# Attention pipeline: PSUM bank of the value transposes, order of the stages in a step, and the start of the prefetch

A Trainium2 kernel in Tile, reviewed for correctness before it was run.

## The reference

~~~python
import math
import jax, jax.numpy as jnp
from jax import lax
import numpy as np
D_MODEL = 1024
BATCH = 1
SEQ = 2048
DEPTH = 1
HEAD_DIM = 64
HEADS_PER_GROUP = 8
ATTN_GROUPS = ((128, 1), (512, 4), (2048, 16))
N_GROUPS = len(ATTN_GROUPS)
N_ATTN_HEADS = N_GROUPS * HEADS_PER_GROUP
ATTN_WIDTH = HEADS_PER_GROUP * HEAD_DIM
QKV_WIDTH = N_GROUPS * 3 * ATTN_WIDTH
BLOCK = 128
POOL_WINDOWS = (2, 4, 8, 16)
POOL_GROUPS = len(POOL_WINDOWS)
POOL_WIDTH = D_MODEL // 2
PGW = POOL_WIDTH // POOL_GROUPS
NUM_BUCKETS = 32
MAX_DISTANCE = 2048
EPS = 1e-6
SPLIT_SIZES = (QKV_WIDTH, ATTN_WIDTH, POOL_WIDTH, POOL_WIDTH, D_MODEL, D_MODEL)
SPLIT_POINTS = (QKV_WIDTH,
                QKV_WIDTH + ATTN_WIDTH,
                QKV_WIDTH + ATTN_WIDTH + POOL_WIDTH,
                QKV_WIDTH + ATTN_WIDTH + 2 * POOL_WIDTH,
                QKV_WIDTH + ATTN_WIDTH + 2 * POOL_WIDTH + D_MODEL)
IN_WIDTH = QKV_WIDTH + ATTN_WIDTH + 2 * POOL_WIDTH + 2 * D_MODEL
kernel_name = "hybrid_dilated_attn_pool_gated_block"
def rmsnorm(x, g):
    xf = x.astype(jnp.float32)
    y = xf * lax.rsqrt(jnp.mean(xf * xf, axis=-1, keepdims=True) + EPS)
    return (y * g.astype(jnp.float32)).astype(x.dtype)
def t5_bucket(n):
    max_exact = NUM_BUCKETS // 2
    nf = jnp.maximum(n, 1).astype(jnp.float32)
    large = max_exact + (jnp.log(nf / max_exact) / math.log(MAX_DISTANCE / max_exact)
                         * (NUM_BUCKETS - max_exact)).astype(jnp.int32)
    large = jnp.minimum(large, NUM_BUCKETS - 1)
    return jnp.where(n < max_exact, n, large)
def to_sub(t, dil):
    B, S = t.shape[:2]
    L = S // dil
    t = t.reshape((B, L, dil) + t.shape[2:])
    t = jnp.moveaxis(t, 2, 1)
    return t.reshape((B * dil, L) + t.shape[3:])
def from_sub(t, B, dil):
    L = t.shape[1]
    t = t.reshape((B, dil, L) + t.shape[2:])
    t = jnp.moveaxis(t, 1, 2)
    return t.reshape((B, L * dil) + t.shape[3:])
def dilated_window_attention(q, k, v, dil, n_back, bias_g):
    B, S, H, Dh = q.shape
    L = S // dil
    nb = -(-L // BLOCK)
    pad = nb * BLOCK - L
    Bd = B * dil
    def sub(t):
        return jnp.pad(to_sub(t, dil), ((0, 0), (0, pad), (0, 0), (0, 0)))
    def band(t):
        tp = jnp.pad(t, ((0, 0), (BLOCK, 0), (0, 0), (0, 0)))
        prev = tp[:, :-BLOCK].reshape(Bd, nb, BLOCK, H, Dh)
        cur = t.reshape(Bd, nb, BLOCK, H, Dh)
        return jnp.concatenate([prev, cur], axis=2)
    qb = sub(q).reshape(Bd, nb, BLOCK, H, Dh)
    kb = band(sub(k))
    vb = band(sub(v))
    i = jnp.arange(BLOCK)[:, None]
    j = jnp.arange(2 * BLOCK)[None, :]
    dist = BLOCK + i - j
    band_ok = (dist >= 0) & (dist <= n_back)
    key_ok = (jnp.arange(nb)[:, None, None] * BLOCK - BLOCK + j[None]) >= 0
    mask = band_ok[None] & key_ok
    bucket = t5_bucket(jnp.clip(dist, 0, n_back) * dil)
    bias = jnp.transpose(bias_g[bucket].astype(jnp.float32), (2, 0, 1))
    logits = jnp.einsum('znqhd,znkhd->znhqk', qb, kb).astype(jnp.float32) * (HEAD_DIM ** -0.5)
    logits = jnp.where(mask[None, :, None], logits + bias[None, None], -jnp.inf)
    m = jnp.max(logits, axis=-1, keepdims=True)
    p = jnp.exp(logits - m)
    denom = jnp.sum(p, axis=-1)
    o = jnp.einsum('znhqk,znkhd->znqhd', p.astype(vb.dtype), vb).astype(jnp.float32)
    o = o / jnp.moveaxis(denom, 2, 3)[..., None]
    lse = jnp.moveaxis(m[..., 0] + jnp.log(denom), 2, 3)
    o = o.reshape(Bd, nb * BLOCK, H, Dh)[:, :L]
    lse = lse.reshape(Bd, nb * BLOCK, H)[:, :L]
    return from_sub(o, B, dil), from_sub(lse, B, dil)
def multiscale_pool(u):
    B, S, C = u.shape
    uf = u.astype(jnp.float32)
    csp = jnp.pad(jnp.cumsum(uf, axis=1), ((0, 0), (1, 0), (0, 0)))
    t = jnp.arange(S)
    outs = []
    for g, win in enumerate(POOL_WINDOWS):
        cg = csp[:, :, g * PGW:(g + 1) * PGW]
        lo = jnp.maximum(t + 1 - win, 0)
        s = cg[:, 1:] - cg[:, lo]
        cnt = jnp.minimum(t + 1, win).astype(jnp.float32)
        outs.append(s / cnt[None, :, None])
    return jnp.concatenate(outs, axis=-1) - uf
def setup_inputs(seed: int = 0) -> dict:
    key = jax.random.key(seed)
    ks = jax.random.split(key, 14)
    f32 = jnp.float32
    nrm = lambda k, shape, s: (jax.random.normal(k, shape, f32) * s).astype(f32)
    return {
        "x": nrm(ks[0], (BATCH, SEQ, D_MODEL), 1.0),
        "c": nrm(ks[1], (BATCH, D_MODEL), 1.0),
        "norm_g": 1.0 + nrm(ks[2], (DEPTH, D_MODEL), 0.05),
        "w_ada": nrm(ks[3], (DEPTH, D_MODEL, 3 * D_MODEL), 0.5 * D_MODEL ** -0.5),
        "b_ada": nrm(ks[4], (DEPTH, 3 * D_MODEL), 0.01),
        "w_in": nrm(ks[5], (DEPTH, D_MODEL, IN_WIDTH), D_MODEL ** -0.5),
        "pool_w": nrm(ks[6], (DEPTH, POOL_GROUPS, PGW, PGW), PGW ** -0.5),
        "pool_scale": 1.0 + nrm(ks[7], (DEPTH, POOL_WIDTH), 0.1),
        "w_attn_br": nrm(ks[8], (DEPTH, ATTN_WIDTH, D_MODEL), ATTN_WIDTH ** -0.5),
        "w_pool_br": nrm(ks[9], (DEPTH, POOL_WIDTH, D_MODEL), POOL_WIDTH ** -0.5),
        "w_out": nrm(ks[10], (DEPTH, D_MODEL, D_MODEL), D_MODEL ** -0.5),
        "rel_bias": nrm(ks[11], (NUM_BUCKETS, N_ATTN_HEADS), 0.5),
        "final_g": 1.0 + nrm(ks[12], (D_MODEL,), 0.05),
    }
def reference(x, c, norm_g, w_ada, b_ada, w_in, pool_w, pool_scale, w_attn_br, w_pool_br, w_out, rel_bias, final_g):
    B, S, D = x.shape
    for l in range(DEPTH):
        mod = c @ w_ada[l] + b_ada[l]
        shift, scale, gate = jnp.split(mod, 3, axis=-1)
        h = rmsnorm(x, norm_g[l]) * (1.0 + scale[:, None]) + shift[:, None]
        proj = h @ w_in[l]
        qkv, z_attn, u_pool, z_pool, g_attn, g_pool = jnp.split(proj, SPLIT_POINTS, axis=-1)
        qkv = qkv.reshape(B, S, N_GROUPS, 3, HEADS_PER_GROUP, HEAD_DIM)
        outs, lses = [], []
        for gi, (win, dil) in enumerate(ATTN_GROUPS):
            bias_g = rel_bias[:, gi * HEADS_PER_GROUP:(gi + 1) * HEADS_PER_GROUP]
            o, lse = dilated_window_attention(qkv[:, :, gi, 0], qkv[:, :, gi, 1], qkv[:, :, gi, 2],
                                              dil, win // dil, bias_g)
            outs.append(o)
            lses.append(lse)
        wts = jax.nn.softmax(jnp.stack(lses, axis=0), axis=0)
        attn = jnp.sum(wts[..., None] * jnp.stack(outs, axis=0), axis=0)
        attn = attn.reshape(B, S, ATTN_WIDTH).astype(x.dtype)
        y_attn = (attn * jax.nn.silu(z_attn)) @ w_attn_br[l]
        pooled = multiscale_pool(u_pool).reshape(B, S, POOL_GROUPS, PGW)
        mixed = jnp.einsum('bsgc,gce->bsge', pooled, pool_w[l].astype(jnp.float32))
        mixed = (mixed.reshape(B, S, POOL_WIDTH) * pool_scale[l]).astype(x.dtype)
        y_pool = (mixed * jax.nn.silu(z_pool)) @ w_pool_br[l]
        merged = jax.nn.sigmoid(g_attn) * y_attn + jax.nn.sigmoid(g_pool) * y_pool
        x = x + gate[:, None] * (merged @ w_out[l])
    return rmsnorm(x, final_g)
_drawn_inputs = setup_inputs
def setup_inputs(seed=0):
    import zlib
    import numpy as np
    out = dict(_drawn_inputs(seed))
    spreads = {}
    factors = {'norm_g': 3.259, 'b_ada': 8.0}
    for name, (base, spread) in spreads.items():
        noise = np.random.default_rng([zlib.crc32(name.encode()), seed]).standard_normal(out[name].shape)
        drawn = base * np.exp(spread * noise) if base else spread * noise
        out[name] = __import__('jax').numpy.asarray(drawn.astype(out[name].dtype))
    for name, factor in factors.items():
        out[name] = (out[name] * factor).astype(out[name].dtype)
    return out
~~~

## The kernel before

This version passed the check below.

Parts that the change does not touch are left out, as marked.

~~~python
from contextlib import ExitStack
from itertools import chain, islice
import numpy as np
import concourse.bass as bass
import concourse.tile as tile
from concourse import mybir
from concourse.masks import make_identity
from concourse._compat import with_exitstack
F32 = mybir.dt.float32
F32R = mybir.dt.float32r
AF = mybir.ActivationFunctionType
ALU = mybir.AluOpType
AX = mybir.AxisListType
PSUM = bass.MemoryType.PSUM
DRAM = bass.MemoryType.DRAM
P = 128
S = 2048
D = 1024
HALF = 1024
KC = D // P
NH = 8
EPS = 1e-6
NEG = -1e30
OFF_Z, OFF_U, OFF_ZP, OFF_GA, OFF_GP = 4608, 5120, 5632, 6144, 7168
WINS = (2, 4, 8, 16)
STEP = (1, 4, 8)
NHIST = (1, 4, 8)
GORDER = (1, 2, 0)
PAD = 16
FW = 383
RW = 132
NBIG = 34
# ... lines 33 to 37 left out
def bucket_table():
    bucket = buckets()
    tab = np.zeros((33, 3, FW), np.float32)
    for g in range(3):
        for s in range(FW):
            e = 255 - s
            if 0 <= e <= (128, 128, 256)[g] and (g < 2 or e % 2 == 0):
                tab[bucket[e * STEP[g]], g, s] = 1.0
            else:
# ... lines 47 to 95 left out
def weave(main, n_main, side, n_side, skip=0):
    done = 0
    for i, _ in enumerate(main):
        while i >= skip and done < (i + 1 - skip) * n_side // (n_main - skip):
            done += 1
            next(side, None)
def mixed(main, side):
    for _ in main:
        next(side, None)
        yield
@with_exitstack
def block_kernel(ctx: ExitStack, tc: tile.TileContext, x, cols, b_gate, w_ada, wpk, pool_w, rel_bias, final_g, onehot,
                 cntw, prevs, out):
    nc = tc.nc
    const = ctx.enter_context(tc.tile_pool(name="const", bufs=1))
    big = ctx.enter_context(tc.tile_pool(name="big", bufs=NBIG))
    wp = ctx.enter_context(tc.tile_pool(name="wp", bufs=1))
    att = ctx.enter_context(tc.tile_pool(name="att", bufs=2))
    sm = ctx.enter_context(tc.tile_pool(name="sm", bufs=4))
    dram = ctx.enter_context(tc.tile_pool(name="dram", bufs=1, space=DRAM))
    ps_mm = ctx.enter_context(tc.tile_pool(name="ps_mm", bufs=2, space=PSUM))
    ps_qk = ctx.enter_context(tc.tile_pool(name="ps_qk", bufs=2, space=PSUM))
    ps_t = ctx.enter_context(tc.tile_pool(name="ps_t", bufs=1, space=PSUM))
    ps_o = ctx.enter_context(tc.tile_pool(name="ps_o", bufs=1, space=PSUM))
# ... lines 120 to 127 left out
    def tick(n=1):
        for p in pending_stores:
            p[0] -= n
        freed[:] = [i - 1 for i in freed]
        while freed and freed[0] <= 0:
            freed.pop(0)
            fetch_part()
        while pending_stores and pending_stores[0][0] <= 0:
            _, dst, src = pending_stores.pop(0)
            nc.sync.dma_start(out=dst, in_=src)
    def b4(dtype=F32, name="b", n=HALF):
        cnt[0] += 1
        return big.tile([P, n], dtype, name=f"{name}{cnt[0]}", tag="b")
    def mm():
        return ps_mm.tile([P, HALF], F32, name="mm", tag="mm")
    def tp():
        return ps_t.tile([P, 512], F32, name="tp", tag="tp")
# ... lines 145 to 149 left out
    def fetch_raw():
        i = state["raw"]
        if i < len(order):
            t = wp.tile([P, HALF], F32, name="wraw", tag="wraw", bufs=2)
# ... lines 154 to 156 left out
    def fetch_part(copy=nc.vector.tensor_copy):
# ... lines 158 to 162 left out
        hi = wp.tile([P, 512], F32R, name="whi", tag="whi", bufs=6)
        lo = wp.tile([P, 512], F32R, name="wlo", tag="wlo", bufs=6)
# ... lines 165 to 186 left out
    def mm3(ps, wparts, mparts, csl=slice(0, P), frees=True):
        nk = len(wparts)
        for k in range(nk):
            whi, wlo = wparts[k][0][:, csl], wparts[k][1][:, csl]
            mhi, mlo = mparts[k]
            for j, (w, m) in enumerate(((whi, mhi), (whi, mlo), (wlo, mhi))):
                for n in range(2):
                    nc.tensor.matmul(ps[:, n * 512:(n + 1) * 512], lhsT=w, rhs=m[:, n * 512:(n + 1) * 512],
                                     start=(k == 0 and j == 0), stop=(k == nk - 1 and j == 2))
            if frees and k in (nk // 2 - 1, nk - 1):
                free()
            tick()
            yield
    ident = const.tile([P, P], F32, name="ident")
    make_identity(nc, ident)
    ones = const.tile([P, P], F32, name="ones")
    nc.vector.memset(ones, 1.0)
    col = const.tile([P, 36], F32, name="col")
    nc.sync.dma_start(out=col, in_=cols)
    c_col, ng_col, bsh_col, bsc_col, psc_col = (col[:, a:b] for a, b in ((0, 8), (8, 16), (16, 24), (24, 32), (32, 36)))
    cw = const.tile([P, 4, 16], F32, name="cw")
    prevm = const.tile([P, 2, P], mybir.dt.bfloat16, name="prevm")
    mhalf = const.tile([P, 1], F32, name="mhalf")
# ... lines 210 to 212 left out
    def rstd(ssq, eng=nc.vector):
        ms = sm.tile([P, 1], F32, name="ms")
        eng.tensor_scalar(out=ms, in0=ssq, scalar1=1.0 / D, scalar2=EPS, op0=ALU.mult, op1=ALU.add)
        r = sm.tile([P, 1], F32, name="r")
# ... lines 217 to 222 left out
    def x_norm(xt):
        junk = att.tile([P, D], mybir.dt.bfloat16, name="junk", tag="l", bufs=3)
        ssq = sm.tile([P, 1], F32, name="ssq")
# ... lines 226 to 229 left out
    btab = dram.tile([3, NH, P, 256], F32, name="btab")
    fd = dram.tile([3, NH, FW], F32, name="fd")
    rb = const.tile([33, 24], F32, name="rb")
# ... lines 233 to 251 left out
    def bank(i):
        if i % 4 < 2:
            return ps_qk.tile([P, 512], F32, name="hp", tag="qk")
        return tp() if i % 4 == 2 else ps_o.tile([P, 512], F32, name="ops", tag="ops")
    def transposed_x(tiles, p0, hp_):
        n = len(tiles) * P
        for k in range(KC):
# ... lines 259 to 264 left out
            t = att.tile([P, 512], F32, name="hraw", tag="l", bufs=3)[:, :n]
# ... lines 266 to 268 left out
            (nc.gpsimd if k % 2 else nc.vector).tensor_tensor(out=lo, in0=t, in1=hi.bitcast(F32), op=ALU.subtract)
            yield
    xT = [b4(name="xT") for _ in range(KC)]
    def raw_x(q, k):
# ... lines 273 to 276 left out
    shift_c = const.tile([P, KC], F32, name="shift_c")
    scale_c = const.tile([P, KC], F32, name="scale_c")
    gmul = const.tile([P, KC], F32, name="gmul")
# ... lines 280 to 319 left out
    def next_h(hp_, tiles):
        for p in range(0, 8, 2):
            for i, _ in enumerate(transposed_x(tiles[p:p + 2], p, hp_)):
                if p and p < 6 and i in (3, 4):
                    x_norm(tiles[p + i - 1])
                yield
            if p < 4:
                tiles += [new_x(1, p + 4), new_x(1, p + 5)]
    kh = [[dram.tile([NHIST[g], P, 2, P], F32, name=f"kh{g}_{q}") for q in range(4)] for g in range(3)]
    vh = [[dram.tile([NHIST[g], P, P], F32, name=f"vh{g}_{q}") for q in range(4)] for g in range(3)]
    attn_d = [dram.tile([P, 4, HALF], F32, name=f"attn_d{h}") for h in range(2)]
    rows = [[dram.tile([HALF, 2, RW], F32, name=f"rows{h}_{q}") for q in range(4)] for h in range(2)]
    ucar = const.tile([P, 4, PAD], F32, name="ucar")
    gate_d = dram.tile([P, D], F32, name="gate_d")
    def first_unit(res):
# ... lines 335 to 362 left out
        vp = [ps_qk.tile([P, 512], F32, name="vp", tag="qk") for _ in range(2)]
        dsts = [[kp[:, :512], kp[:, 512:]], [qp[:, :512], qp[:, 512:]], vp]
        def products(k, bs):
            hhi, hlo = hparts[k]
            for b in bs:
                whi, wlo = wts[b][k]
                for j, (w, m) in enumerate(((whi, hhi), (whi, hlo), (wlo, hhi))):
                    for n in range(2):
                        nc.tensor.matmul(dsts[b][n], lhsT=w, rhs=m[:, n * 512:(n + 1) * 512],
                                         start=(k == 0 and j == 0), stop=(k == KC - 1 and j == 2))
        for b in range(4):
            h_chunk(2 * b, nc.gpsimd if 0 < b < 3 else nc.vector)
# ... lines 375 to 380 left out
                ada_columns(b + 1, accs[b + 1])
            products(2 * b, range(2))
            if b == 0:
                ada_columns(b + 1, accs[b + 1])
            products(2 * b, range(2, 3))
            tick()
            products(2 * b + 1, range(3))
            if b % 2:
                for _ in range(3):
                    free()
            tick()
        tick()
        bias_tables()
        nc.sync.dma_start(out=cw, in_=cntw)
        put_k(0, g, 0, kp, res)
        put_q(g, qp, res)
        vT = res["vT"] = b4(name="vT")
        for n in range(2):
            nc.scalar.copy(out=vT.rearrange("p (r n i) -> p n r i", r=4, n=2)[:, n],
                           in_=vp[n].rearrange("p (i r) -> p r i", r=4))
        load_bias(g, 0, res)
    def by_slot(t, g):
        return t if g == 0 else t.rearrange("p (r i) -> p r i", r=STEP[g])
    def put_k(h, g, hp, ps, res):
        nh = NHIST[g]
        khi, klo = b4(F32R, "khi"), b4(F32R, "klo")
        nc.scalar.copy(out=by_slot(khi, g), in_=by_tile(ps, g))
        nc.vector.tensor_tensor(out=by_slot(klo, g), in0=by_tile(ps, g), in1=by_slot(khi, g).bitcast(F32),
                                op=ALU.subtract)
        if h == 0:
            for i, t in enumerate((khi, klo)):
                if g == 1:
                    src = t.rearrange("p (r n i) -> p r n i", r=4, n=2)[:, :, 1, :]
                else:
                    src = t[:, HALF - nh * P:].rearrange("p (t i) -> p t i", i=P)
                store(kh[g][hp][:, :, i, :].rearrange("t p i -> p t i"), src.bitcast(F32))
        res["k"] = khi, klo
    def put_q(g, ps, res):
        qhi, qlo = b4(F32R, "qhi"), b4(F32R, "qlo")
        nc.scalar.activation(out=by_slot(qhi, g), in_=by_tile(ps, g), func=AF.Copy, scale=0.125)
        nc.vector.scalar_tensor_tensor(out=by_slot(qlo, g), in0=by_tile(ps, g), scalar=0.125,
                                       in1=by_slot(qhi, g).bitcast(F32), op0=ALU.mult, op1=ALU.subtract)
        res["q"] = qhi, qlo
    def load_bias(g, hp, res):
        bt = res["bias"] = att.tile([P, 2, 256], F32, name="bias", tag="bias", bufs=2)
        nc.sync.dma_start(out=bt, in_=btab[g, 2 * hp:2 * hp + 2].rearrange("h q k -> q h k"))
    def unit(h, g, hp, hparts, res):
        ps = mm()
        yield from mm3(ps, take("col"), hparts)
        put_k(h, g, hp, ps, res)
        ps = mm()
        yield from mm3(ps, take("col"), hparts)
        put_q(g, ps, res)
        load_bias(g, hp, res)
        ps = mm()
        yield from mm3(ps, take("col"), hparts)
        vT = res["vT"] = b4(name="vT")
        nc.scalar.copy(out=by_slot(vT, g), in_=by_tile(ps, g))
    def attention(h, g, hp, res):
        ks, qs = res["k"], res["q"]
        v = b4(name="v")
        vcur = [v[:, t * P:(t + 1) * P] for t in range(8)]
        bt = res["bias"]
        edge = lambda t: g == 2 or (g == 1 and t < 4) or (g == 0 and t == 0)
        st = [{} for _ in range(8)]
        if g == 0:
            attnT = b4(name="attnT")
        def prefetch(t):
            if t >= 8:
                return
            d = st[t]
            d["prev"] = None
            if h == 1 and edge(t):
                ht = {0: 0, 1: t % 4, 2: t}[g]
                d["kh"] = att.tile([P, 2, 256], F32R, name="khist", tag="khist", bufs=3)
                nc.sync.dma_start(out=d["kh"][:, :, 0:P].bitcast(F32), in_=kh[g][hp][ht])
                k0 = kslot(g, t)
                for i in range(2):
                    nc.sync.dma_start(out=d["kh"][:, i, P:256].bitcast(F32), in_=ks[i][:, k0:k0 + P].bitcast(F32))
                d["prev"] = att.tile([P, P], F32, name="vhist", tag="vhist", bufs=4)
                nc.sync.dma_start(out=d["prev"], in_=vh[g][hp][ht])
            elif not edge(t):
                d["prev"] = vcur[t - (1, 4)[g]]
        def flip(q):
            ps = tp()
            for t in range(4 * q, 4 * q + 4):
                k0 = kslot(g, t)
                nc.tensor.transpose(ps[:, (t % 4) * P:(t % 4) * P + P], res["vT"][:, k0:k0 + P], ident)
            nc.scalar.copy(out=v[:, q * 512:(q + 1) * 512], in_=ps)
            for t in range(4 * q, 4 * q + 4) if h == 0 else ():
                i = t - 8 + NHIST[g]
                if i >= 0 and g < 2:
                    store(vh[g][hp][i], vcur[t])
                elif i >= 0:
                    for j in range(2):
                        store(vh[g][hp][i][1 - j::2], vcur[t][j::2])
        def logits(t):
            d = st[t]
            if g == 0:
                d["row3"] = sm.tile([P, 3, RW], F32, name="row3", tag="row3", bufs=5)
                nc.sync.dma_start(out=d["row3"][:, 0:2, :], in_=rows[h][hp][t * P:(t + 1) * P])
                d["rw"] = d["row3"][:, 2, :]
            else:
                d["rw"] = sm.tile([P, RW], F32, name="row", tag="row", bufs=5)
            nk = d["nk"] = P if h == 0 and edge(t) else 256
            l = d["l"] = att.tile([P, 2, 256], F32, name="l", tag="l", bufs=3)
            rw = d["rw"]
            k0 = kslot(g, t)
            if nk == P:
                keys = [k[:, k0:k0 + P] for k in ks]
            elif not edge(t):
                keys = [k[:, k0 - P:k0 + P] for k in ks]
            else:
                keys = [d["kh"][:, i, :] for i in range(2)]
            qt = [q[:, k0:k0 + P] for q in qs]
            qks = [ps_qk.tile([P, 512], F32, name="qk", tag="qk") for _ in range(2)]
            for j, (qi, ki) in enumerate(((0, 0), (1, 0), (0, 1))):
                for i in range(2):
                    a = slice(64 * i, 64 * i + 64)
                    nc.tensor.matmul(qks[i][:, :nk], lhsT=qt[qi][a], rhs=keys[ki][a], start=(j == 0), stop=(j == 2))
            nm = rw[:, 128:130]
            for i in range(2):
                nc.vector.tensor_tensor_reduce(out=l[:, i, :nk], in0=qks[i][:, :nk], in1=bt[:, i, 256 - nk:],
                                               scale=-1.0, scalar=1e38, op0=ALU.add, op1=ALU.min,
                                               accum_out=nm[:, i:i + 1])
            for i in range(2):
                nc.scalar.activation(out=l[:, i, :nk], in_=l[:, i, :nk], func=AF.Exp, scale=-1.0,
                                     bias=nm[:, i:i + 1], accum_out=rw[:, 130 + i:131 + i])
            if nk == 256:
                prev, cur = l[:, :, 0:P], l[:, :, P:256]
                if g < 2:
                    d["far"] = sm.tile([P, 2], F32, name="far")
                    junk = att.tile([P, P], mybir.dt.bfloat16, name="dot", tag="dot", bufs=1)
                    nc.vector.tensor_tensor(out=cur, in0=cur, in1=prev, op=ALU.add)
                    for i in range(2):
                        nc.vector.tensor_tensor_reduce(out=junk, in0=prev[:, i, :], in1=ident, scale=1.0, scalar=0.0,
                                                       op0=ALU.mult, op1=ALU.add, accum_out=d["far"][:, i:i + 1])
                else:
                    for i in range(2):
                        nc.vector.tensor_tensor(out=cur[:, :, i::2], in0=cur[:, :, i::2], in1=prev[:, :, 1 - i::2],
                                                op=ALU.add)
        def transposed(t):
            d = st[t]
            nk = d["nk"]
            pps = tp()[:, :256].rearrange("p (i q) -> p i q", i=2)
            for i in range(2):
                nc.tensor.transpose(pps[:, i, :], d["l"][:, i, nk - P:nk], ident)
            pT = d["pT"] = att.tile([P, 2, 2, P], F32, name="pT", tag="pT", bufs=2)
            nc.scalar.copy(out=pT[:, 1], in_=pps)
            if nk == 256:
                m = prevm[:, g // 2, :].unsqueeze(1).broadcast_to([P, 2, P])
                nc.gpsimd.tensor_tensor(out=pT[:, 0], in0=pT[:, 1], in1=m, op=ALU.mult)
                nc.gpsimd.tensor_tensor(out=pT[:, 1], in0=pT[:, 1], in1=pT[:, 0], op=ALU.subtract)
                if g < 2:
                    vd = d["vd"] = att.tile([P, P], F32, name="vd", tag="vd", bufs=2)
                    nc.gpsimd.tensor_tensor(out=vd, in0=d["prev"], in1=vcur[t], op=ALU.subtract)
        def output(t):
            d = st[t]
            ops = ps_o.tile([P, 512], F32, name="ops", tag="ops")
            full = d["nk"] == 256
            vs = [(1, vcur[t])] + ([(0, d["prev"])] if full else [])
            for i in range(2):
                hs = slice(i * 64, (i + 1) * 64)
                for b, vv in vs:
                    nc.tensor.matmul(ops[:, hs], lhsT=d["pT"][:, b, i, :], rhs=vv[:, hs], start=(b == 1),
                                     stop=(b == 0 or not full))
            rw = d["rw"]
            if full and g < 2:
                for i in range(2):
                    hs = slice(i * 64, (i + 1) * 64)
                    nc.vector.scalar_tensor_tensor(out=rw[:, hs], in0=d["vd"][:, hs], scalar=d["far"][:, i:i + 1],
                                                   in1=ops[:, hs], op0=ALU.mult, op1=ALU.add)
            else:
                nc.vector.tensor_copy(out=rw[:, 0:P], in_=ops[:, :P])
            if g:
                dst = rows[h][hp][:, g - 1, :]
                if g == 1:
                    n, r = divmod(t, 4)
                    dst = dst[512 * n + r:512 * (n + 1):4, :]
                else:
                    dst = dst[t::8, :]
                store(dst, rw, 2)
                return
            row = d["row3"]
            nm, den = row[:, :, 128:130], row[:, :, 130:132]
            mn = sm.tile([P, 1, 2], F32, name="mn")
            nc.vector.tensor_reduce(out=mn.rearrange("p o h -> p (o h)"), in_=nm.rearrange("p g h -> p h g"),
                                    axis=AX.X, op=ALU.min)
            e = sm.tile([P, 3, 2], F32, name="e")
            nc.vector.tensor_tensor(out=e, in0=mn.broadcast_to([P, 3, 2]), in1=nm, op=ALU.subtract)
            nc.scalar.activation(out=e, in_=e, func=AF.Exp)
            wd = sm.tile([P, 3, 2], F32, name="wd")
            nc.vector.tensor_tensor(out=wd, in0=e, in1=den, op=ALU.mult)
            sd = sm.tile([P, 1, 2], F32, name="sd")
            nc.vector.tensor_reduce(out=sd.rearrange("p o h -> p (o h)"), in_=wd.rearrange("p g h -> p h g"),
                                    axis=AX.X, op=ALU.add)
            nc.vector.reciprocal(out=sd, in_=sd)
            nc.vector.tensor_tensor(out=e, in0=e, in1=sd.broadcast_to([P, 3, 2]), op=ALU.mult)
            ov = row[:, :, 0:P].rearrange("p g (h c) -> p g h c", c=64)
            nc.vector.tensor_tensor(out=ov, in0=ov, in1=e.unsqueeze(3).broadcast_to([P, 3, 2, 64]), op=ALU.mult)
            nc.vector.tensor_tensor(out=row[:, 0, 0:P], in0=row[:, 0, 0:P], in1=row[:, 1, 0:P], op=ALU.add)
            nc.vector.tensor_tensor(out=row[:, 0, 0:P], in0=row[:, 0, 0:P], in1=row[:, 2, 0:P], op=ALU.add)
        def joined(t):
            aps = tp() if t < 7 else ps_o.tile([P, 512], F32, name="ops", tag="ops")
            nc.tensor.transpose(aps[:, :P], st[t]["row3"][:, 0, 0:P], ident)
            nc.scalar.copy(out=attnT[:, t * P:(t + 1) * P], in_=aps[:, :P])
        prefetch(0)
        prefetch(1)
        yield
        for s in range(12):
            if s < 8:
                prefetch(s + 2)
                logits(s)
                yield
            if s < 2:
                flip(s)
                yield
            if 1 <= s < 9:
                transposed(s - 1)
                yield
            if 2 <= s < 10:
                output(s - 2)
                yield
            if g == 0 and 4 <= s:
                joined(s - 4)
                yield
        if g == 0:
            store(attn_d[h][:, hp, :], attnT)
    def sigmoid(ps):
        s = b4(name="sg")
        nc.scalar.activation(out=s, in_=ps, func=AF.Sigmoid)
        return s
    def msplit(m, eng=nc.gpsimd):
        hi, lo = b4(F32R, "mhi"), b4(F32R, "mlo")
        nc.scalar.copy(out=hi, in_=m)
        eng.tensor_tensor(out=lo, in0=m, in1=hi.bitcast(F32), op=ALU.subtract)
        return [(hi[:, j * 512:(j + 1) * 512], lo[:, j * 512:(j + 1) * 512]) for j in range(2)]
    def branch(hparts, gated, merged, mparts=None):
        add = bool(merged)
        if not add:
            merged += [[], []]
        for u in range(4):
            if not add:
                for q in range(2):
                    merged[q].append(b4(name="mg"))
            for j in range(2):
                ps = mm()
                yield from mm3(ps, take("col"), hparts)
                sg = sigmoid(ps)
                if j == 0:
                    wb = take("wide0")
                elif u == 3 and add:
                    for i in range(3):
                        mparts += msplit(merged[0][i])
                ps = mm()
                yield from mm3(ps, wb, gated, slice(j * P, (j + 1) * P), frees=(j == 1))
                msl = slice(j * 512, j * 512 + 512)
                for q in range(2):
                    psl = slice(q * 512, q * 512 + 512)
                    if not add:
                        nc.vector.tensor_tensor(out=merged[q][u][:, msl], in0=ps[:, psl], in1=sg[:, psl], op=ALU.mult)
                    else:
                        nc.vector.tensor_tensor(out=sg[:, psl], in0=ps[:, psl], in1=sg[:, psl], op=ALU.mult)
                        m = merged[q][u][:, msl]
                        (nc.vector if u == 3 else nc.gpsimd).tensor_tensor(out=m, in0=m, in1=sg[:, psl], op=ALU.add)
        if add:
            mparts += msplit(merged[0][3])
    def pool_in(h, hparts, pooled, todo):
        for gi in range(4):
            ps = mm()
            for _ in mm3(ps, take("col"), hparts):
                next(todo[0], None) if todo else None
                yield
            cur = b4(name="u0")
            nc.scalar.copy(out=cur, in_=ps)
            todo[:] = [chain(*todo, pool_sums(h, gi, cur, pooled))]
    def pool_sums(h, gi, u0, pooled):
        pad = ucar[:, gi, :]
        if h == 0:
            pad = sm.tile([P, PAD], F32, name="pad", tag="pad")
            nc.vector.memset(pad, 0.0)
            nc.vector.tensor_copy(out=ucar[:, gi, :], in_=u0[:, HALF - PAD:])
        cur = u0
        d = 1
        while d < WINS[gi]:
            nxt = b4(name="us")
            nc.vector.tensor_tensor(out=nxt[:, d:], in0=cur[:, d:], in1=cur[:, :HALF - d], op=ALU.add)
            nc.vector.tensor_tensor(out=nxt[:, :d], in0=cur[:, :d], in1=pad[:, PAD - d:], op=ALU.add)
            if 2 * d < WINS[gi]:
                npad = sm.tile([P, PAD], F32, name="pad", tag="pad")
                nc.vector.tensor_tensor(out=npad[:, 2 * d - 1:], in0=pad[:, 2 * d - 1:], in1=pad[:, d - 1:PAD - d],
                                        op=ALU.add)
                pad = npad
            cur = nxt
            d *= 2
            yield
        if h == 0:
            nc.vector.tensor_tensor(out=cur[:, :PAD], in0=cur[:, :PAD], in1=cw[:, gi, :], op=ALU.mult)
        nc.vector.scalar_tensor_tensor(out=cur, in0=cur, scalar=1.0 / WINS[gi], in1=u0, op0=ALU.mult, op1=ALU.subtract)
        yield
        phi, plo = b4(F32R, "phi"), b4(F32R, "plo")
        split(phi, plo, cur)
        pooled.append((phi, plo))
        yield
    def pool_weights():
        pw = b4(name="pw", n=512)
        nc.sync.dma_start(out=pw.rearrange("c (g e) -> c g e", e=P), in_=pool_w.rearrange("g c e -> c g e"))
        pwh = b4(F32R, "pwh", 512)
        pwl = b4(F32R, "pwl", 512)
        split(pwh, pwl, pw)
        return pwh, pwl
    def pool_out(hparts, pooled, gated, pwh, pwl, todo):
        for gi in range(4):
            ps = mm()
            for _ in mm3(ps, take("col"), hparts):
                next(todo[0], None)
                yield
            assert len(pooled) > gi
            sg = sigmoid(ps)
# ... lines 700 to 712 left out
    def attn_gate(h, hparts, gated):
        for c in range(4):
            ps = mm()
            yield from mm3(ps, take("col"), hparts)
            sg = sigmoid(ps)
            nc.vector.tensor_tensor(out=sg, in0=ps, in1=sg, op=ALU.mult)
# ... lines 719 to 724 left out
    def gate_rows():
# ... lines 726 to 729 left out
        for k in range(KC + 2):
# ... lines 731 to 733 left out
            if k >= 2:
                ada_add(acc, ts[k - 2], k - 2)
            yield
        for _ in range(4):
            yield
        for n in range(2):
            sl = slice(n * 512, (n + 1) * 512)
            ps = tp()
            nc.tensor.matmul(ps, lhsT=ones, rhs=acc[:, sl], start=True, stop=True)
            nc.vector.tensor_tensor(out=bg[:, sl], in0=ps, in1=bg[:, sl], op=ALU.add)
            yield
        nc.sync.dma_start(out=gate_d, in_=bg)
    def out_half(h, q, mparts, rows_bc):
        gate_bc, fg_bc = rows_bc
        lag = 2 - h * q
        ys, ssqs = [], []
        for p in range(4):
            y = b4(name="y")
            load_x(h, 4 * q + p, y)
            ys.append(y)
            ssqs.append(sm.tile([P, 4], F32, name="ssq4"))
        def finish(n, p, t):
            y = ys[p][:, n * 256:(n + 1) * 256]
            (nc.gpsimd if n < 2 else nc.vector).tensor_tensor(out=y, in0=y, in1=t, op=ALU.add)
            nc.scalar.activation(out=t, in_=y, func=AF.Square, accum_out=ssqs[p][:, n:n + 1])
        def normed(p):
            y = ys[p]
            ssq = sm.tile([P, 1], F32, name="ssq")
            nc.vector.tensor_reduce(out=ssq, in_=ssqs[p], axis=AX.X, op=ALU.add)
            r = rstd(ssq, nc.gpsimd)
            yo = b4(name="yo")
            nc.vector.tensor_tensor(out=yo, in0=y, in1=fg_bc, op=ALU.mult)
            nc.scalar.activation(out=yo, in_=yo, func=AF.Copy, scale=r)
            t0 = h * HALF + (4 * q + p) * P
            store(out[t0:t0 + P, :], yo, 2)
        for n in range(4):
            wo = take("wide0") + take("wide1")
            pst = mm()
            def product(k, p, fresh, last, pos):
                mhi, mlo = (t[:, p * P:(p + 1) * P] for t in mparts[k])
                for i, (st, mv) in enumerate(((mhi, wo[k][0]), (mhi, wo[k][1]), (mlo, wo[k][0]))):
                    nc.tensor.matmul(pst[:, pos:pos + 256], lhsT=st, rhs=mv, start=(fresh and i == 0),
                                     stop=(last and i == 2))
            if n < 3:
                for k in range(KC):
                    for p in range(4):
                        product(k, p, k == 0 and p % 2 == 0, k == KC - 1 and p % 2 == 1, p * 256)
                    if k % 2:
                        free()
                    tick()
                    yield
                t = b4(name="yt").rearrange("p (t c) -> p t c", c=256)
                gn = gate_bc[:, n * 256:(n + 1) * 256].unsqueeze(1).broadcast_to([P, 4, 256])
                nc.vector.tensor_tensor(out=t, in0=pst.rearrange("p (t c) -> p t c", c=256), in1=gn, op=ALU.mult)
                for p in range(4):
                    finish(n, p, t[:, p, :])
            else:
                for p in range(4):
                    if p:
                        pst = mm()
                    for k in range(KC):
                        product(k, p, k == 0, k == KC - 1, 0)
                        if p == 3 and k % 2:
                            free()
                        if k % 4 == 3:
                            tick()
                            yield
                    t = att.tile([P, 256], F32, name="yt", tag="pT", bufs=2)
                    nc.vector.tensor_tensor(out=t, in0=pst[:, :256], in1=gate_bc[:, n * 256:],
                                            op=ALU.mult)
                    finish(n, p, t)
                    if p >= lag:
                        normed(p - lag)
                for p in range(4 - lag, 4):
                    normed(p)
    for h in range(2):
        queue, n_queue = iter(()), 0
        gates = gate_rows() if h == 0 else iter(())
        for hp in range(4):
            for g in GORDER:
                res = {}
                if not (h or hp) and g == GORDER[0]:
                    first_unit(res)
                    start.close()
                    ctx.enter_context(tc.manual_schedule(engines={et.PE, et.SP}))
                    tile_constants()
                else:
                    main = unit(h, g, hp, hparts, res)
                    weave(mixed(main, gates) if hp or g == GORDER[-1] else main, 24, queue, n_queue, 1)
                    run(queue)
                queue = attention(h, g, hp, res)
                n_queue = 28 if g else 36
        pooled, merged, gated = [], [], []
        pwh, pwl = pool_weights()
        todo = []
        weave(pool_in(h, hparts, pooled, todo), 32, queue, n_queue)
        run(queue)
        run(pool_out(hparts, pooled, gated, pwh, pwl, todo))
        run(branch(hparts, gated, merged))
        gated = []
        run(attn_gate(h, hparts, gated))
        m0 = []
        run(branch(hparts, gated, merged, m0))
        rows_bc = b4(name="gate"), b4(name="fg")
        nc.sync.dma_start(out=rows_bc[0], in_=gate_d)
        nc.sync.dma_start(out=rows_bc[1], in_=final_g.partition_broadcast(P))
        mparts = []
        xs1, hparts = [], [] if h == 0 else hparts
        def ahead():
            for i in range(4):
                if h == 0:
                    xs1.append(new_x(1, i))
                yield
            for i in range(4):
                mparts.extend(msplit(merged[1][i], nc.vector))
                yield
                if h == 0:
                    x_norm(xs1[i])
                yield
        side = ahead()
        weave(out_half(h, 0, m0, rows_bc), 32, side, 12, 2)
        run(side)
        if h == 0:
            side = next_h(hparts, xs1)
            weave(out_half(h, 1, mparts, rows_bc), 32, side, 32, 1)
            run(side)
        else:
            run(out_half(h, 1, mparts, rows_bc))
    tick(100)
_OUT_SHAPE = (S, D)
def kernel(**inputs):
    import concourse.bacc as _bacc
    import concourse.tile as _tile
    from concourse import mybir as _mybir
    from concourse.bass_utils import run_bass_kernel_spmd as _run
    v = {k: np.asarray(a) for k, a in inputs.items()}
    chunks = lambda a: a.reshape(-1, P).T
    b_ada = v["b_ada"][0]
    cols = np.concatenate([chunks(v["c"][0]), chunks(v["norm_g"][0]), chunks(b_ada[:D]), chunks(b_ada[D:2 * D]),
                           chunks(v["pool_scale"][0])], axis=1)
    cntw = np.stack([np.float32(w) / np.minimum(np.arange(1, PAD + 1), w).astype(np.float32) for w in WINS])
    wpk = pack_weights({"in": v["w_in"][0], "abr": v["w_attn_br"][0], "pbr": v["w_pool_br"][0], "out": v["w_out"][0]})
    arrs = {
        "x": v["x"][0], "cols": cols, "b_gate": b_ada[2 * D:], "w_ada": v["w_ada"][0], "wpk": wpk,
        "pool_w": v["pool_w"][0], "rel_bias": v["rel_bias"], "final_g": v["final_g"],
        "onehot": bucket_table().reshape(33, 3 * FW),
        "cntw": np.ascontiguousarray(np.broadcast_to(cntw, (P, 4, PAD))),
        "prevs": prev_masks(),
    }
    nc = _bacc.Bacc("TRN2", target_bir_lowering=False, num_devices=1)
    arrays, args = {}, []
    for name, a in arrs.items():
        a = np.ascontiguousarray(a)
        arrays[f"in_{name}_dram"] = a
        args.append(nc.dram_tensor(f"in_{name}_dram", a.shape, _mybir.dt.from_np(a.dtype), kind="ExternalInput").ap())
    args.append(nc.dram_tensor("out_0_dram", _OUT_SHAPE, F32, kind="ExternalOutput").ap())
    with _tile.TileContext(nc) as tc:
        block_kernel(tc, *args)
    r = _run(nc, [arrays], core_ids=[0])
    return r.results[0]["out_0_dram"].reshape(1, S, D)
~~~

## The change

The change smooths the attention pipeline that is woven between the projection matmuls. The value transposes in `flip` move to the `ops` bank, so within the attention `tp` is left to the probability transposes and `joined`. `joined(s - 4)` now runs ahead of `transposed` and `output`, and an extra yield gives the last `output` more distance from the last `transposed`. Each attention generator is advanced once as soon as it is made, so its history prefetch goes out before the next unit's matmuls and the woven step counts stay at 28 and 36.

~~~diff
--- before.py
+++ after.py
@@ -461,9 +461,9 @@
                 nc.sync.dma_start(out=d["prev"], in_=vh[g][hp][ht])
             elif not edge(t):
                 d["prev"] = vcur[t - (1, 4)[g]]
         def flip(q):
-            ps = tp()
+            ps = ps_o.tile([P, 512], F32, name="vf", tag="ops")
             for t in range(4 * q, 4 * q + 4):
                 k0 = kslot(g, t)
                 nc.tensor.transpose(ps[:, (t % 4) * P:(t % 4) * P + P], res["vT"][:, k0:k0 + P], ident)
             nc.scalar.copy(out=v[:, q * 512:(q + 1) * 512], in_=ps)
@@ -594,16 +594,18 @@
                 yield
             if s < 2:
                 flip(s)
                 yield
+            if g == 0 and 4 <= s:
+                joined(s - 4)
+                yield
             if 1 <= s < 9:
                 transposed(s - 1)
                 yield
             if 2 <= s < 10:
+                if s == 9:
+                    yield
                 output(s - 2)
-                yield
-            if g == 0 and 4 <= s:
-                joined(s - 4)
                 yield
         if g == 0:
             store(attn_d[h][:, hp, :], attnT)
     def sigmoid(ps):
@@ -821,8 +823,9 @@
                     main = unit(h, g, hp, hparts, res)
                     weave(mixed(main, gates) if hp or g == GORDER[-1] else main, 24, queue, n_queue, 1)
                     run(queue)
                 queue = attention(h, g, hp, res)
+                next(queue)
                 n_queue = 28 if g else 36
         pooled, merged, gated = [], [], []
         pwh, pwl = pool_weights()
         todo = []
~~~

## The check

The check is the build for the chip, then a run in the instruction-level simulator with its race detector on. The run must end, and the outputs must be finite and agree with the reference within bounds. The ways it can end:

A. it passes
B. a data race: two accesses to the same memory (SBUF, PSUM or DRAM) that nothing orders, a PSUM bank conflict among them
C. a semaphore race: a wait that different increments can meet, or an increment or clear that is not ordered with a wait and can change what the wait sees
D. deadlock or hang: instructions wait on each other for ever, whether the build finds the cycle, the simulator stops, or the run times out
E. NaN or inf turns up in an output or on the way
F. wrong values: finite, but they differ from the reference by more than the check allows
G. a read of memory that was never written or still holds another tile's data, or an access out of bounds
H. the build refuses the kernel: no space, an operand or instruction that the hardware rules do not allow, or a check of the builder such as low-precision accumulation
I. the chip stops the program with an error

## The review, before the run

**`flip` in the `ops` bank.** `ps_o` has one buffer. Its users in an attention are, in PE order, `flip(0)`, `flip(1)`, `output(0..7)` and `joined(7)`. Each is evacuated by ACT or DVE, and each evacuation depends on earlier PE work and, for full tiles with g<2 in `output`, also on `far` from DVE and `vd` from GpSimd. The new tile has the same `[P, 512]` F32 shape, so it fits the bank. No cycle found.

**Stage order.** `joined(s - 4)` reads `row3` finished by `output(s - 4)`, which ran at step s-2. `row3` has 5 buffers. At `logits(s)` tiles s-4..s are live, so it fits. `tp` is used in sequence by `joined` and `transposed`. Safe.

**Early prefetch.** `next(queue)` runs after `unit` has filled `res`, and after `run(queue)` has drained the previous attention. With h=0 it emits nothing. With h=1 it emits two `khist`/`vhist` loads that wait on `put_k`, old DRAM stores and, where a `khist` or `vhist` slot is reused, its earlier users. `khist` and `vhist` pressure at later steps is as before.

**Step counts.** After the initial `next`, g≠0 needs 28 further calls and g=0 needs 36, matching `n_queue`. With g≠0, `output(6)` is call 25, the blank yield is 26, `output(7)` is 27 and the end is 28.

**The `rows` round trip through DRAM.** This deserves the least trust. Groups 1 and 2 write with `store(dst, rw, 2)`. That store is only queued; by its use in `tick` it is emitted after two ticks. Group 0 reads back in `logits`: `nc.sync.dma_start(out=d["row3"][:, 0:2, :], in_=rows[h][hp][t * P:(t + 1) * P])`. Tile can order the load after the store only if the store is emitted first, so the tick count carries correctness.

- The g=2 queue is woven into the g=0 unit with `n_main=24`, `n_side=28`, `skip=1`. At i=22, 22·28//23 = 26 calls are done; at i=23, 28 are. So `output(7)` is emitted at i=23, after that step's tick, with two ticks still owed.
- For hp=0..2 the next main is a `unit` with `skip=1`. Nothing is taken at i=0. At i=1 one call is taken, now `logits(0)`. Two ticks have passed and `tick()` precedes `yield` in `mm3`, so the store is already out. This is safe by exactly one step.
- For hp=3 the next main is `weave(pool_in(h, hparts, pooled, todo), 32, queue, n_queue)`, with `skip=0`. At i=0, 1·36//32 = 1 call is taken. Before the change that call was the prefetch, and `logits(0)` came at i=1 after the second tick. Now the prefetch has already been consumed by `next(queue)`, so `logits(0)` comes at i=0 after only one tick. `pool_weights()` contains no visible tick.

The load of `rows[h][3][0:128]` is therefore emitted before the store of g=2, t=7. That store targets `dst[t::8]`, so rows 7, 15, …, 127 of slot 1 are missing: 16 of 128 partitions. Each `rows{h}_{q}` tile has its own name and is written once, so these bytes have never been written and hold NaN. The late store becomes an ordered write-after-read, so this is not a data race.

If the load went through, `row3[:, 1, :]` would carry NaN in its values, `nm` and `den`. The exp, the weights and the multiply into `ov` would all take it, and it would reach `attnT` and the output. Later tiles are safe: `logits(1)` is call 3, at i=2.

**What could save it.** The body of `store` is not shown. If its third argument were not a tick delay, or `take` ticked, the order might survive. The uses in `tick` and the previous version's exact two-tick margin argue against both.

**Numerics and build.** No operand, dtype or matmul flag changes, and SBUF demand is essentially unchanged.

The cause is a read of unwritten DRAM. Because such memory is filled with NaN, the likeliest first symptom is a non-finite value.

Chances: A 8, B 4, C 1, D 6, E 52, F 3, G 24, H 1, I 1.
Forecast: E.

## The result

The version produced NaN or inf.

~~~text
NonfiniteError: rows0_3_164 has 2112 nan elements, 6.25%
~~~

## The repair

A later version passed the same check. Against the failing version:

~~~diff
--- before.py
+++ after.py
@@ -823,19 +823,19 @@
                     main = unit(h, g, hp, hparts, res)
                     weave(mixed(main, gates) if hp or g == GORDER[-1] else main, 24, queue, n_queue, 1)
                     run(queue)
                 queue = attention(h, g, hp, res)
                 next(queue)
                 n_queue = 28 if g else 36
         pooled, merged, gated = [], [], []
         pwh, pwl = pool_weights()
         todo = []
-        weave(pool_in(h, hparts, pooled, todo), 32, queue, n_queue)
+        weave(pool_in(h, hparts, pooled, todo), 32, queue, n_queue, 1)
         run(queue)
         run(pool_out(hparts, pooled, gated, pwh, pwl, todo))
         run(branch(hparts, gated, merged))
         gated = []
         run(attn_gate(h, hparts, gated))
         m0 = []
         run(branch(hparts, gated, merged, m0))
         rows_bc = b4(name="gate"), b4(name="fg")
         nc.sync.dma_start(out=rows_bc[0], in_=gate_d)
~~~

## Why

Group 0 reads from DRAM what group 2 writes there. In `logits` the read is `nc.sync.dma_start(out=d["row3"][:, 0:2, :], in_=rows[h][hp][t * P:(t + 1) * P])`. The write is `store(dst, rw, 2)` in `output`. By its use in `tick`, such a store waits in `pending_stores` and becomes a DMA two ticks later at the earliest. Tile can make a load wait only for a store already emitted.

**The write.** The g=2 attention is woven into the g=0 unit with 24 trips, 28 calls and `skip=1`. By trip i, `i * 28 // 23` calls are done: 26 at i=22 and 28 at i=23. After the `next(queue)`, `output(6)` is call 25, the added blank `yield` is call 26 and `output(7)` is call 27. So the last store is queued at i=23, after that trip's `tick()`, and still owes two ticks.

**The read.** For hp=3 the g=0 attention is woven into `weave(pool_in(h, hparts, pooled, todo), 32, queue, n_queue)`, with no skip. At i=0, `1 * 36 // 32` is 1 call. In the version before the change that call was the prefetch, and `logits(0)` came at i=1, after two ticks. Now `next(queue)` has already taken the prefetch, so call 1 is `logits(0)`, after one tick. The load of rows 0 to 127 is emitted before the store.

**The message.** `dst[t::8]` with t=7 gives 16 of those 128 rows, in slot 1, with `RW` = 132 elements each: 16 × 132 = 2112. The load covers 128 × 2 × 132 = 33792 elements, and 2112 of 33792 is 6.25%. The name `rows0_3_164` fits `f"rows{h}_{q}"` with h=0 and q=3. The other stores were in time: `output(6)` falls at i=21 and has its two ticks by i=23.

Two added lines act together. Without the blank yield, `output(7)` would be call 26, at i=22, and its store would go out in the tick of `pool_in`'s trip 0, before `logits(0)` (counted, not run). The blank yield put it back on call 27, while nothing moved the reader back.

**The repair.** Its only changed line passes a skip of 1 to the `pool_in` weave. Nothing is then taken at i=0. At i=1, `1 * 36 // 31` is 1, so `logits(0)` follows two ticks and the store. At i=31 all 36 calls are done. This restores the order, so it cures the fault. The hp=0 to 2 weaves already had `skip=1`. The `flip` bank, the place of `joined`, the blank yield and `next(queue)` all stay in the passing version.

The margin stays exact: one trip earlier would fail again, since the order still rests on tick counts. The body of `store` is left out; that its third argument is a tick count is inferred from `tick`, the exact element count and the repair. The run stopped in the first half; the same counts for h=1 point to the same fault there, not run.

## On a chip

By the code, yes: the load is emitted ahead of the store that should feed it, so rows 7, 15, …, 127 of group 2 for the last head pair would be combined from whatever that DRAM held, which can give wrong or non-finite attention. What unwritten DRAM holds on a chip is not shown, so the symptom there is open.

## The review in hindsight

The review named the cause, the head pair, the 16 missing rows and the letter. The deciding step was comparing call numbers with ticks for each weave separately: "Now the prefetch has already been consumed by `next(queue)`, so `logits(0)` comes at i=0 after only one tick." It also used the default `skip=0` to separate hp=3 from hp=0 to 2.

One part of the cause was passed over. The blank yield was named only under "Step counts", as call 26 of the 28. Counting the g=2 calls without it puts `output(7)` on call 26, at i=22, one trip earlier, where the store would have been in time (not run). The fault therefore needs both added lines.

A small slip: "With h=1 it emits two `khist`/`vhist` loads" holds for groups 1 and 2; in group 0 only t=0 is an edge, so only one `khist`/`vhist` pair is filled. This did not affect the result.

## What to carry to other kernels

When a store is queued and emitted some ticks later, the emission order of store and load is part of correctness, because Tile can only order a load after a store it has already seen. After any change that advances a generator early, or adds or removes a yield, recount the last producer call and the first consumer call for every place that drives them, including the one with a different skip or trip count. A matching total number of steps does not show that the first steps still come late enough. The size of a NaN count can identify the missing store: here 2112 is 16 rows of 132.
